# A change to a kernel

A Trainium2 kernel in Tile. Each change is traced through the code before it is run; then its result is given, and at the end why.

## The inputs

From the reference program:

~~~python
D_MODEL = 1024
BATCH = 1
SEQ = 1024
DEPTH = 2
N_A_LAYERS = (DEPTH + 1) // 2
N_B_LAYERS = DEPTH - N_A_LAYERS
HEAD_DIM = 64
N_HEADS = D_MODEL // HEAD_DIM
N_KV = 4
GQA_R = N_HEADS // N_KV
KV_DIM = N_KV * HEAD_DIM
NUM_BUCKETS = 32
MAX_DISTANCE = 2048
CMP_BLOCK = 32
CMP_STRIDE = 16
CMP_HIDDEN = 256
SEL_BLOCK = 64
SEL_TOPN = 8
SEL_Q_CHUNK = 16
FORCE_BONUS = 100.0
WIN = 256
BAND_BLOCK = 128
DILATIONS = ((128, 1), (512, 4), (2048, 16))
N_DIL = len(DILATIONS)
FFN_HIDDEN = -(-8 * D_MODEL // (3 * 256)) * 256
RMS_EPS = 1e-6
NEG_INF = -1e30
A_IN_DIM = D_MODEL + 6 * KV_DIM + 3 * N_HEADS
B_Q_DIM = N_DIL * D_MODEL
SHARED_KV_DIM = N_DIL * 2 * KV_DIM
kernel_name = "yoco_nsa_dilated_hybrid"
_drawn_inputs = setup_inputs
def setup_inputs(seed: int = 0) -> dict:
    key = jax.random.key(seed)
    ks = jax.random.split(key, 20)
    f32 = jnp.float32
    nrm = lambda k, shape, s: s * jax.random.normal(k, shape, f32)
    w = lambda k, shape, fan_in: jax.random.normal(k, shape, f32) * fan_in ** -0.5
    gain = lambda k, shape: 1.0 + 0.05 * jax.random.normal(k, shape, f32)
    cmp_in = CMP_BLOCK * HEAD_DIM
    return {
        "x": jax.random.normal(ks[0], (BATCH, SEQ, D_MODEL), f32),
        "rel_bias": nrm(ks[1], (NUM_BUCKETS, N_HEADS), 0.5),
        "norm_mix": gain(ks[2], (DEPTH, D_MODEL)),
        "norm_ffn": gain(ks[3], (DEPTH, D_MODEL)),
        "a_w_in": w(ks[4], (N_A_LAYERS, D_MODEL, A_IN_DIM), D_MODEL),
        "a_b_gate": nrm(ks[5], (N_A_LAYERS, 3 * N_HEADS), 0.1),
        "a_pe_k": nrm(ks[6], (N_A_LAYERS, CMP_BLOCK, HEAD_DIM), 0.1),
        "a_w1_k": w(ks[7], (N_A_LAYERS, cmp_in, CMP_HIDDEN), cmp_in),
        "a_w2_k": w(ks[8], (N_A_LAYERS, CMP_HIDDEN, HEAD_DIM), CMP_HIDDEN),
        "a_pe_v": nrm(ks[9], (N_A_LAYERS, CMP_BLOCK, HEAD_DIM), 0.1),
        "a_w1_v": w(ks[10], (N_A_LAYERS, cmp_in, CMP_HIDDEN), cmp_in),
        "a_w2_v": w(ks[11], (N_A_LAYERS, CMP_HIDDEN, HEAD_DIM), CMP_HIDDEN),
        "a_w_out": w(ks[12], (N_A_LAYERS, D_MODEL, D_MODEL), D_MODEL),
        "kv_norm": gain(ks[13], (D_MODEL,)),
        "kv_w": w(ks[14], (D_MODEL, SHARED_KV_DIM), D_MODEL),
        "b_w_q": w(ks[15], (N_B_LAYERS, D_MODEL, B_Q_DIM), D_MODEL),
        "b_w_out": w(ks[16], (N_B_LAYERS, D_MODEL, D_MODEL), D_MODEL),
        "ffn_w_up": w(ks[17], (DEPTH, D_MODEL, 2 * FFN_HIDDEN), D_MODEL),
        "ffn_w_down": w(ks[18], (DEPTH, FFN_HIDDEN, D_MODEL), FFN_HIDDEN),
        "final_norm": gain(ks[19], (D_MODEL,)),
    }
def setup_inputs(seed=0):
    import zlib
    import numpy as np
    out = dict(_drawn_inputs(seed))
    spreads = {}
    factors = {'norm_mix': 3.182, 'a_b_gate': 5.109, 'a_pe_k': 8.0, 'kv_norm': 5.706}
    for name, (base, spread) in spreads.items():
        noise = np.random.default_rng([zlib.crc32(name.encode()), seed]).standard_normal(out[name].shape)
        drawn = base * np.exp(spread * noise) if base else spread * noise
        out[name] = __import__('jax').numpy.asarray(drawn.astype(out[name].dtype))
    for name, factor in factors.items():
        out[name] = (out[name] * factor).astype(out[name].dtype)
    return out
~~~

## The kernel

This version passes the check below. Parts that the changes do not touch are left out, as marked.

~~~python
import math
from contextlib import ExitStack
import numpy as np
import concourse.bass as bass
import concourse.tile as tile
from concourse import mybir
from concourse._compat import with_exitstack
F32 = mybir.dt.float32
F32R = mybir.dt.float32r
BF = mybir.dt.bfloat16
AF = mybir.ActivationFunctionType
OP = mybir.AluOpType
AX = mybir.AxisListType
PS = bass.MemoryType.PSUM
DR = bass.MemoryType.DRAM
S = 1024
D = 1024
NT = S // 128
KC = D // 128
H = 16
G = 4
DH = 64
FH = 2816
NJ = FH // 128
BIG = 1e30
NS, NP = 3, 3
LA, L1, L2 = 1151, 511, 255
WA, W1, W2 = 1152, 512, 256
# ... lines 29 to 44 left out
    d1 = 255 - np.arange(L1)
# ... lines 46 to 65 left out
    def __init__(self, tag, shape, dtype, where):
        self.tag, self.shape, self.dtype = tag, shape, dtype
        self.slots = [p for p, n in where for _ in range(n)]
        self.i = 0
    def tile(self):
        k = self.i % len(self.slots)
        self.i += 1
        return self.slots[k].tile(self.shape, self.dtype, name=f"{self.tag}{k}", bufs=1)
@with_exitstack
def trunk(ctx, tc, I, out, dbg=None):
    nc = tc.nc
    def pool(c, name, side="left", space=None):
        if space is not None:
            return c.enter_context(tc.tile_pool(name=name, bufs=1, space=space,
                                                **({} if space is DR else {"reuse_waits": "tile"})))
        return c.enter_context(tc.tile_pool(name=name, bufs=1, side=side, reuse_waits="tile"))
    f32 = lambda ap: ap.bitcast(F32)
    x_in = I["x"].rearrange("b s d -> (b s) d")
    out_v = out.rearrange("b s d -> (b s) d")
    dram = pool(ctx, "dram", space=DR)
    cst = pool(ctx, "cst")
    def dump(name, ap):
        if dbg is not None and name in dbg:
            nc.sync.dma_start(dbg[name], ap)
    ident = cst.tile([128, 128], F32, name="ident")
    nc.sync.dma_start(ident, I["ident"])
    eps = cst.tile([128, 1], F32, name="eps")
    nc.vector.memset(eps, 1e-6)
    def gain(name, ap):
        t = cst.tile([128, KC], F32, name=name)
        nc.gpsimd.dma_start(t, ap.rearrange("(k p) -> p k", p=128))
        return t
    g_mix = [gain(f"gmix{i}", I["norm_mix"][i]) for i in range(2)]
    g_ffn = [gain(f"gffn{i}", I["norm_ffn"][i]) for i in range(2)]
    g_kv = gain("gkv", I["kv_norm"])
    def split(H_, L_, src, scale=None):
        if scale is None:
            nc.scalar.activation(H_, src, AF.Copy)
            nc.vector.tensor_sub(L_, src, f32(H_))
        else:
            nc.scalar.activation(H_, src, AF.Copy, scale=scale)
            nc.vector.scalar_tensor_tensor(L_, src, scale, f32(H_), op0=OP.mult, op1=OP.subtract)
    class Weights:
        def __init__(self, where):
            self.rings = [Ring(t, [128, 1024], d, [(p, n[j]) for p, n in where])
                          for j, (t, d) in enumerate((("wraw", F32), ("wh", F32R), ("wl", F32R)))]
        def load(self, src, a, n, gains=None):
            raw, wh, wl = (r.tile() for r in self.rings)
            v = lambda t: t[:, :a * n].rearrange("p (a n) -> p a n", n=n)
            self.last = nc.sync.dma_start(v(raw), src.rearrange("(a p) n -> p a n", p=128))
            if gains is not None:
                nc.gpsimd.tensor_mul(v(raw), v(raw), gains.unsqueeze(2).to_broadcast([128, a, n]))
            split(wh[:, :a * n], wl[:, :a * n], raw[:, :a * n])
# ... lines 119 to 129 stand in the diff
        ss = p.tile([128, 1], F32, name="nss", bufs=4)
        nc.scalar.activation(junk, xt, AF.Square, accum_out=ss)
        rs = p.tile([128, 1], F32, name="nrs", bufs=4)
        nc.scalar.activation(rs, ss, AF.Sqrt, bias=eps, scale=1.0 / D)
        nc.vector.reciprocal(rs, rs)
        return rs
    def norm_to_hT(p, psp, xget, gains, hH, hL):
        for hf in range(2):
            xs = []
            for t in range(4 * hf, 4 * hf + 4):
                xt = xget(t)
                xn = p.tile([128, D], F32, name="nxn", bufs=4)
                rs = row_scale(p, xt, xn)
                nc.vector.tensor_scalar(xn, xt, rs, None, op0=OP.mult)
                xs.append(xn)
            for k in range(KC):
                pt = mmtile(psp)
                for i in range(4):
                    nc.tensor.transpose(pt[:, i * 128:(i + 1) * 128], xs[i][:, k * 128:(k + 1) * 128], ident)
                split(hH[k][:, hf * 512:(hf + 1) * 512], hL[k][:, hf * 512:(hf + 1) * 512], pt,
                      None if gains is None else gains[:, k:k + 1])
    def alloc_hT(p):
        return ([p.tile([128, S], F32R, name=f"hH{k}") for k in range(KC)],
                [p.tile([128, S], F32R, name=f"hL{k}") for k in range(KC)])
    def proj_T(psp, w, hT, evac):
        (wh, wl), (hH, hL) = w, hT
        for hf in range(2):
            ps = mmtile(psp)
            tk = slice(hf * 512, (hf + 1) * 512)
            for k in range(KC):
                mm3(ps, (wh[:, k], wl[:, k]), (hH[k][:, tk], hL[k][:, tk]), k == 0, k == KC - 1)
            evac(ps, hf)
    def tok_proj(psp, ws, n, hT, tokens, evac):
        hH, hL = hT
        for t in range(NT):
            ps = mmtile(psp)
            tk = tokens(t)
            for k in range(KC):
                mm3(ps[:, :n], (hH[k][:, tk], hL[k][:, tk]), ws[k], k == 0, k == KC - 1)
            evac(t, ps)
    def wide(weights, src, n, na, gains=None):
        ws, k = [], 0
# ... lines 172 to 178 left out
    natural = lambda t: slice(t * 128, (t + 1) * 128)
    NL = LA + L1 + L2
    sA = dram.tile([H, 128 * (WA + 1)], F32, name="sA")
    sR = dram.tile([H, NL], F32, name="sR")
    s1 = dram.tile([H, 128 * (W1 + 2)], F32, name="s1")
    s2 = dram.tile([H, 128 * (W2 + 1)], F32, name="s2")
# ... lines 185 to 192 left out
        for lo in range(0, NL, 512):
# ... lines 194 to 200 left out
    def bias_skewed(t, lo, n, pitch, h, prev):
        a, r = t[:], sR[:]
        dst = bass.AP(tensor=a.tensor, offset=a.offset + h * a.ap[0][0], ap=[[a.ap[0][0], 4], [pitch, 128], [1, n]])
        src = bass.AP(tensor=r.tensor, offset=r.offset + h * NL + lo, ap=[[NL, 4], [0, 128], [1, n]])
        with after(prev):
            nc.sync.dma_start(dst, src)
# ... lines 207 to 210 left out
        ps = psp.tile([128, 512], F32, name="pt", bufs=NP)
# ... lines 212 to 218 left out
    def evac_o(p, po, dst):
        ov = po[:].rearrange("p (c e q) -> p c e q", e=2, q=128)
        tmp = p.tile([128, 2, 128], F32, name="ot", bufs=2)
        for e in range(2):
            own, oth = slice(64 * e, 64 * e + 64), slice(64 - 64 * e, 128 - 64 * e)
            nc.scalar.activation(tmp[own], ov[oth, :, e, :], AF.Copy)
            nc.vector.tensor_add(dst[own], ov[own, :, e, :], tmp[own])
    def pipelined(jobs, lag=1):
        waiting = []
        for j in jobs:
            waiting.append(j())
            if len(waiting) > lag:
                waiting.pop(0)()
        for b in waiting:
            b()
    def store_heads(dst, t, cols):
        for b in range(2):
            for z in range(2):
                nc.gpsimd.dma_start(dst(b, z)[:, cols], f32(t[z][b * 64:(b + 1) * 64]))
    qS = dram.tile([H, 128, S], F32, name="qS")
    kS = dram.tile([2, G, 2, DH, S], F32, name="kS")
# ... lines 240 to 246 stand in the diff
    vc = ares.tile([128, G, 128], F32R, name="vc")
    hctx = ExitStack()
    hT = alloc_hT(pool(hctx, "hTa", "right"))
    ppctx = ExitStack()
    psp = pool(ppctx, "pp", space=PS)
    with ExitStack() as c:
        wts = Weights([(pool(c, "pw", "right"), (3, 5, 5))])
        with ExitStack() as c2:
            np_ = pool(c2, "pn")
            def xget(t):
                xt = np_.tile([128, D], F32, name="nx", bufs=3)
                nc.sync.dma_start(xt, x_in[t * 128:(t + 1) * 128])
                return xt
            norm_to_hT(np_, psp, xget, g_mix[0], *hT)
        cctx = ExitStack()
        cp = pool(cctx, "pc")
        st = pool(c, "pst", "right")
        def evac_c(kc2, ch):
            def f(ps, hf):
                for b in range(2):
                    g = 2 * ch + b
                    src = ps[b * 64:(b + 1) * 64]
# ... lines 269 to 274 left out
        def blocks_proj(i):
            kc2 = cp.tile([128, G, S + 16], F32, name="kc2")
            nc.gpsimd.memset(kc2[:, :, S - 1:], 0.0)
            for ch in range(2):
                c0 = 1024 + 256 * i + 128 * ch
# ... lines 280 to 309 left out
                hl = cp.tile([128, 2, 256], F32R, name="hl")
# ... lines 311 to 325 left out
            def f(t, ps):
                vt = st.tile([128, G, 128], F32R, name="vt", bufs=2)
                split(vt[:, :, 0:64], vt[:, :, 64:128], ps[:, :256].rearrange("p (g d) -> p g d", d=64))
                nc.gpsimd.dma_start(vS[i, t], f32(vt))
                if i == 1:
                    nc.vector.tensor_copy(gates[:, t, :], ps[:, 256:304])
# ... lines 332 to 335 left out
        steps = compress(0, kc2, wts)
# ... lines 337 to 345 left out
        for _ in steps:
# ... lines 347 to 349 left out
            def f(ps, hf):
                t = [st.tile([128, 512], F32R, name=n, bufs=2) for n in ("sth", "stl")]
                split(*t, ps)
                store_heads(lambda b, z: kS[i, 2 * ch + b, z], t, slice(hf * 512, (hf + 1) * 512))
            return f
        def evac_q(ch):
            def f(ps, hf):
                t = [st.tile([128, 512], F32R, name=n, bufs=2) for n in ("sth", "stl")]
                split(*t, ps, -DH ** -0.5)
                store_heads(lambda b, z: qS[2 * ch + b, z * 64:(z + 1) * 64], t, slice(hf * 512, (hf + 1) * 512))
# ... lines 360 to 365 left out
        steps = compress(1, kc2, wts)
# ... lines 367 to 371 left out
        for _ in steps:
# ... lines 373 to 378 left out
        for ch in range(2, 8):
# ... lines 380 to 382 left out
    oT = pool(oT_ctx, "oTa", "right").tile([128, KC, S], F32, name="oT")
    with ExitStack() as c:
        kB = pool(c, "aB")
        wk = pool(c, "aw")
        psp = pool(c, "ap", space=PS)
# ... lines 388 to 403 left out
        def load_group(g):
            Q, T, TW = [], [], []
            K = [[rK.tile() for _ in range(2)] for _ in range(2)]
# ... lines 407 to 435 left out
        def cmp_job(g, t):
            Q, T, TW, C, K, V = grp[g]
# ... lines 438 to 478 left out
                s2_ = wk.tile([128, 16], F32, name="s2", bufs=2)
# ... lines 480 to 482 left out
                mt = psp.tile([128, 512], F32, name="pt", bufs=NP)
# ... lines 484 to 487 left out
            dg = wk.tile([128, 4], F32, name="dg", bufs=3)
# ... lines 489 to 496 left out
        def dense_job(g, t, br, hp):
            Q, T, TW, C, K, V = grp[g]
# ... lines 499 to 526 left out
            for e in range(2):
                nc.scalar.activation(P[:, e, :n], P[:, e, :n], AF.Exp, bias=mm[:, e:e + 1], scale=-1.0,
                                     accum_out=sm[:, e:e + 1])
# ... lines 530 to 533 left out
            def back():
                po = po_[g, t]
                for b0 in range(0, nb, 2):
                    bs = range(b0, min(b0 + 2, nb))
                    th, tl = transposed(wk, psp, [P[:, e, b * 128:(b + 1) * 128] for b in bs for e in range(2)], 128)
                    for i, b in enumerate(bs):
                        last = br == 1 and b == nb - 1
                        cs = slice(i * 256, (i + 1) * 256)
                        o_ = po[:, hp * 256:(hp + 1) * 256]
                        v_ = V[br - 1][:, k0 + b, :]
                        nc.tensor.matmul(o_, v_, th[:, cs], start=False, stop=False, skip_group_check=True)
                        nc.tensor.matmul(o_, v_, tl[:, cs], start=False, stop=last, skip_group_check=True)
                if br == 1 and hp == 1:
                    evac_o(wk, po, oT[:, 2 * g:2 * g + 2, tok(t)])
            return back
        def jobs():
            load_group(0)
            yield lambda: cmp_job(*units[0])
            for i, u in enumerate(units):
                if u[1] == 1 and u[0] + 1 < G:
                    load_group(u[0] + 1)
                yield lambda: dense_job(*u, 2, 0)
                if i + 1 < len(units):
                    yield lambda: cmp_job(*units[i + 1])
                yield lambda: dense_job(*u, 2, 1)
                yield lambda: dense_job(*u, 1, 0)
# ... lines 560 to 686 stand in the diff
        psp = pool(c, "bp", space=PS)
        crows = [bB.tile([128, S], F32R, name=f"crow{i}") for i in range(2)]
        rs_f = wk.tile([128, 4, 128], F32, name="rows", bufs=1)
        nc.sync.dma_start(rs_f, I["rowsel"])
        rowsel = bB.tile([128, 4, 128], F32R, name="rowsel")
        nc.vector.tensor_copy(rowsel, rs_f)
        for crow in crows:
            for a in range(2):
                nc.scalar.activation(crow[:, a * 512:(a + 1) * 512], rs_f, AF.Copy, scale=0.0)
        rQ = [Ring(f"Q{i}", [128, S], F32R, [(bB if i == 0 else bA, 4)]) for i in range(3)]
        rK = [Ring(f"K{i}", [128, S], F32R, [(bB if i == 0 else bA, 2)]) for i in range(3)]
        rV = [Ring(f"V{i}", [128, NT, 128], F32R, [(bB if i == 0 else bA, 1)]) for i in range(3)]
        rT0 = Ring("T0", [128, 256], F32, [(bB, 5)])
        rT12 = Ring("T12", [128, 384], F32, [(bA, 4), (bB, 4)])
        grp = {}
        def load(i, g):
            Q = [rQ[i].tile() for _ in range(4)]
            K = [rK[i].tile() for _ in range(2)]
            V = rV[i].tile()
# ... lines 706 to 712 left out
        def load_T12(g, e):
            T = []
# ... lines 715 to 720 left out
        def load_T0(g):
            T = []
# ... lines 723 to 731 left out
            P = wk.tile([128, 2, 384], F32, name="P", bufs=4)
# ... lines 733 to 793 left out
                px = psp.tile([128, 512], F32, name="pt", bufs=NP)
# ... lines 795 to 799 left out
            px = psp.tile([128, 512], F32, name="pt", bufs=NP)
# ... lines 801 to 805 left out
            cc = wk.tile([128, NT, 8], F32, name="cc", bufs=2)
# ... lines 807 to 820 left out
                px = psp.tile([128, 512], F32, name="pt", bufs=NP)
# ... lines 822 to 830 left out
                        px = psp.tile([128, 512], F32, name="pt", bufs=NP)
# ... lines 832 to 835 left out
        def jobs():
# ... lines 837 to 842 left out
            for g in range(G):
                grp["st", g] = (wk.tile([128, NT, 8], F32, name="st12", bufs=2),
                                wk.tile([128, NT, 8], F32, name="st0", bufs=2),
                                wk.tile([128, 2, S], F32, name="o12", bufs=2))
                for r in range(8):
# ... lines 848 to 851 left out
                    if r == 1:
                        load(0, g)
                        load_T0(g)
                merges[g] = merge(g)
                for t in range(NT):
                    for hp in range(2):
                        yield lambda: near_job(g, t, hp)
                    if t in (2, 4):
                        next(merges[g])
                    if t == 1 and g + 1 < G:
                        loads12(g + 1)
        merges = {}
        pipelined(jobs())
        for _ in merges[G - 1]:
# ... lines 866 to 882 stand in the diff
def kernel(**inputs):
    import concourse.bacc as bacc
    from concourse.bass_utils import run_bass_kernel_spmd
    nc = bacc.Bacc("TRN2", target_bir_lowering=False, num_devices=1)
    arrays, aps = {}, {}
    consts = shape_constants()
    for name in _INS + list(consts):
        a = np.ascontiguousarray(inputs[name] if name in _INS else consts[name])
        arrays[f"in_{name}_dram"] = a
        aps[name] = nc.dram_tensor(f"in_{name}_dram", a.shape, mybir.dt.from_np(a.dtype), kind="ExternalInput").ap()
    o = nc.dram_tensor("out_0_dram", (1, S, D), F32, kind="ExternalOutput").ap()
# ... lines 894 to 897 left out
~~~

## The check

Each version is built for the chip and then run in the instruction-level simulator with its race detector on. The run must end, and the outputs must be finite and agree with the reference within bounds. A version can fail by a data race, a semaphore race, a deadlock, NaN or inf, wrong values, a read of memory that it has not written, or a refusal by the build. The simulator fills memory that was never written with NaN and refuses most reads of bytes that still belong to an earlier tile. Tile gives a tile its slot at its first write; tiles of one tag take their slots in the order in which the code first writes them, while other ready work may be reordered; a deadlock over slots is found when the kernel is built.

## Change 1, to the kernel above

~~~diff
--- before.py
+++ after.py
@@ -119,11 +119,11 @@
             return v(wh), v(wl)
     def after(prev):
         return tc.issue_after(prev.ins) if prev is not None else ExitStack()
-    def mm3(ps, lhs, rhs, first, last):
+    def mm3(ps, lhs, rhs, first, last, shared=False):
         (lh, ll), (rh, rl) = lhs, rhs
-        nc.tensor.matmul(ps, lh, rh, start=first, stop=False)
-        nc.tensor.matmul(ps, lh, rl, start=False, stop=False)
-        nc.tensor.matmul(ps, ll, rh, start=False, stop=last)
+        nc.tensor.matmul(ps, lh, rh, start=first, stop=False, skip_group_check=bool(shared))
+        nc.tensor.matmul(ps, lh, rl, start=False, stop=False, skip_group_check=bool(shared))
+        nc.tensor.matmul(ps, ll, rh, start=False, stop=last, skip_group_check=bool(shared))
     def mmtile(psp):
         return psp.tile([128, 512], F32, name="mm", bufs=4)
     def row_scale(p, xt, junk):
@@ -240,7 +240,7 @@
     vS = dram.tile([2, NT, 128, G, 128], F32, name="vS")
     W = I["a_w_in"][0]
     actx, oT_ctx, kctx = ExitStack(), ExitStack(), ExitStack()
-    ares = pool(actx, "ares", "right")
+    ares = pool(actx, "ares")
     gates = ares.tile([128, NT, 48], F32, name="gates")
     kcH = ares.tile([128, G, DH], F32R, name="kcH")
     kcL = ares.tile([128, G, DH], F32R, name="kcL")
@@ -560,127 +560,500 @@
                 yield lambda: dense_job(*u, 1, 1)
         pipelined(jobs())
     kctx.close()
+    actx.close()
     dump("oT", oT)
-    def out_proj(weights, psp, hT, xr, w):
-        hH, hL = hT
-        for hf in range(2):
-            for k in range(KC):
-                tk = slice(hf * 512, (hf + 1) * 512)
-                split(hH[k][:, tk], hL[k][:, tk], oT[:, k, tk])
-        for hf in range(2):
-            ws = wide(weights, w[:, hf * 512:(hf + 1) * 512], 512, 2)
-            def evac(t, ps):
-                xs = xr[:, t, hf * 512:(hf + 1) * 512]
-                nc.vector.tensor_add(xs, xs, ps)
-            tok_proj(psp, ws, 512, hT, natural, evac)
-    def ffn(p, weights, psp, hT, xr, layer):
+    class Pairs:
+        def __init__(self, p, n):
+            self.p, self.n = p, n
+        def __call__(self, src, eng=None):
+            h, l = [self.p.tile([128, 512], F32R, name=n_, bufs=self.n) for n_ in ("ph", "pl")]
+            nc.scalar.activation(h, src, AF.Copy)
+            (eng or nc.vector).tensor_sub(l, src, f32(h))
+            return h, l
+    class Turns:
+        def __init__(self, parts):
+            self.parts, self.i = parts, 0
+        def __call__(self):
+            self.i += 1
+            return self.parts[(self.i - 1) % len(self.parts)]
+    def part(t, i):
+        return t[0][:, i * 128:(i + 1) * 128], t[1][:, i * 128:(i + 1) * 128]
+    def staged(steps):
+        run = None
+        for prep in steps:
+            nxt = prep()
+            if run is not None:
+                run()
+            run = nxt
+        run()
+    def bank_of(ps, name):
+        return ps.tile([128, 512], F32, name=name, bufs=1)
+    def rows_steps(ps, spare, pairs, tmp, blocks, xr):
+        X, tA, tB = [], [], []
+        n = len(blocks)
+        def step(ops, onX, where, sums=None, whole=False):
+            def operands(i):
+                if sums is not None:
+                    sums(i, *blocks[i])
+                return pairs(ops[0](i)), pairs(ops[1](i))
+            def prep():
+                ready = [operands(0)]
+                def run():
+                    if whole:
+                        ready.extend(operands(i) for i in range(1, n))
+                        order = [(i, t) for t in range(4) for i in range(n)]
+                    else:
+                        order = [(i, t) for i in range(n) for t in range(4)]
+                    banks = X if onX else [bank_of(ps, spare[t % len(spare)]) for t in range(4)]
+                    if onX == 1:
+                        X.extend(bank_of(ps, f"dx{t}") for t in range(4))
+                    for i, t in order:
+                        if i == len(ready):
+                            ready.append(operands(i))
+                        a, b = ready[i]
+                        mm3(banks[t], part(a, t), b, i == 0 and onX != 2, i == n - 1, onX)
+                        if i == n - 1:
+                            for r, c in where:
+                                xs = xr[:, 4 * r + t, c * 512:(c + 1) * 512]
+                                nc.vector.tensor_add(xs, xs, banks[t])
+                return run
+            return prep
+        def sums1(i, a, b):
+            (a11, a21, a12, a22), (b11, b12, b21, b22) = a, b
+            tA.append(tmp("a", i))
+            tB.append(tmp("b", i))
+            nc.gpsimd.tensor_add(tA[i], a21, a22)
+            nc.gpsimd.tensor_sub(tB[i], b12, b11)
+            nc.gpsimd.tensor_sub(a21, a11, a21)
+            nc.gpsimd.tensor_sub(b12, b22, b12)
+        def sums2(i, a, b):
+            (a11, a21, a12, a22), (b11, b12, b21, b22) = a, b
+            nc.gpsimd.tensor_sub(tA[i], tA[i], a11)
+            nc.gpsimd.tensor_sub(tB[i], b22, tB[i])
+            nc.gpsimd.tensor_sub(a12, a12, tA[i])
+            nc.gpsimd.tensor_sub(b21, b21, tB[i])
+        A = lambda j: lambda i: blocks[i][0][j]
+        B = lambda j: lambda i: blocks[i][1][j]
+        T = lambda i: tA[i], lambda i: tB[i]
+        return [step((A(0), B(0)), 1, [(0, 0)]),
+                step((A(2), B(2)), 0, [(0, 0)]),
+                step(T, 0, [(1, 1), (0, 1)], sums1),
+                step(T, 2, [(0, 1)], sums2),
+                step((A(2), B(3)), 0, [(0, 1)]),
+                step((A(1), B(1)), 2, [(1, 1)]),
+                step((A(3), B(2)), 2, [(1, 0)], whole=True)]
+    class Blocks:
+        def __init__(self):
+            self.ops = {}
+        def add(self, p, names):
+            for n in names:
+                self.ops[n] = [tuple(p.tile([128, 512], F32R, name=f"{n}{z}{i}") for z in "hl") for i in range(4)]
+        def split_own(self, name, i, src):
+            h, l = self.ops[name][i]
+            nc.scalar.activation(h, src, AF.Copy)
+            nc.vector.tensor_sub(l, src, f32(h))
+        def scaled(self, tmp, xt, dg):
+            ss = cst.tile([128, 2], F32, name="nss2", bufs=4)
+            for h in range(2):
+                xh, junk = xt[:, h * 512:(h + 1) * 512], tmp("junk")
+                if h == 0:
+                    nc.scalar.activation(junk, xh, AF.Square, accum_out=ss[:, 0:1])
+                else:
+                    nc.vector.tensor_tensor_reduce(out=junk, in0=xh, in1=xh, scale=1.0, scalar=0.0, op0=OP.mult,
+                                                   op1=OP.add, accum_out=ss[:, 1:2])
+            nc.vector.tensor_add(ss[:, 0:1], ss[:, 0:1], ss[:, 1:2])
+            nc.scalar.activation(ss[:, 0:1], ss[:, 0:1], AF.Sqrt, bias=eps, scale=1.0 / D)
+            nc.vector.reciprocal(ss[:, 0:1], ss[:, 0:1])
+            nc.vector.tensor_scalar(dg, ident, ss[:, 0:1], None, op0=OP.mult)
+        def half(self, tmp, ps, banks, xr, gains, hf, raws=None):
+            gain = lambda k: 1.0 if gains is None else gains[:, k:k + 1]
+            banks = Turns(banks)
+            if hf == 1:
+                self.b12, self.b22, self.s = raws[0:4], raws[4:8], raws[8:12]
+            def prep():
+                dgs = tmp("dg")
+                dg = [dgs[:, j * 128:(j + 1) * 128] for j in range(4)]
+                for j in range(4):
+                    self.scaled(tmp, xr[:, 4 * hf + j, :], dg[j])
+                def run():
+                    for i in range(4):
+                        for k in (i, i + 4):
+                            pt = bank_of(ps, banks())
+                            for j in range(4):
+                                nc.tensor.matmul(pt[:, j * 128:(j + 1) * 128],
+                                                 xr[:, 4 * hf + j, k * 128:(k + 1) * 128], dg[j],
+                                                 start=True, stop=True)
+                            if hf == 0:
+                                h, l = self.ops["B11" if k < 4 else "B21"][i]
+                                split(h, l, pt, None if gains is None else gain(k))
+                            else:
+                                nc.scalar.activation((self.b12, self.b22)[k // 4][i], pt, AF.Copy, scale=gain(k))
+                                if k < 4:
+                                    nc.vector.scalar_tensor_tensor(self.s[i], pt, gain(k), f32(self.ops["B11"][i][0]),
+                                                                   op0=OP.mult, op1=OP.subtract)
+                    if hf == 1:
+                        self.sums("T1")
+                return run
+            return prep
+        def sums(self, name):
+            V, P = nc.vector, nc.gpsimd
+            for i in range(4):
+                e = P if i % 2 else V
+                b12, b22, s_ = self.b12[i], self.b22[i], self.s[i]
+                src = s_
+                if name == "T1":
+                    e.tensor_sub(s_, s_, f32(self.ops["B11"][i][1]))
+                elif name == "T2":
+                    e.tensor_sub(s_, b22, s_)
+                elif name == "T3":
+                    e.tensor_sub(b12, b22, b12)
+                    src = b12
+                elif name == "T4":
+                    h, l = self.ops["B21"][i]
+                    e.tensor_sub(s_, f32(h), s_)
+                    e.tensor_add(s_, s_, f32(l))
+                else:
+                    src = b22
+                self.split_own(name, i, src)
+        def first_steps(self, steps, norm):
+            def with_sums(step, name):
+                def prep():
+                    run = step()
+                    self.sums(name)
+                    return run
+                return prep
+            need = dict(m6="T2", m7="T3", m4="T4", m3="B22")
+            out = [f if n not in need else with_sums(f, need[n]) for n, f in steps]
+            return out[:2] + [norm] + out[2:]
+    def cols_steps(ps, banks, order, pairs, tmp, ops, load, done, view=lambda x: x):
+        st = {}
+        nx, ny1, ny2 = banks
+        bank = lambda n, name: st.setdefault(n, bank_of(ps, name)) if n not in st else st[n]
+        def blk(b, a, name, first):
+            for i in range(4):
+                mm3(b, part(a, i), ops[name][i], first and i == 0, i == 3, True)
+        def m1():
+            st["W"] = load()
+            a = pairs(st["W"][0])
+            def run():
+                blk(bank("x", nx), a, "B11", True)
+                st["d0"] = tmp("d0")
+                nc.scalar.activation(st["d0"], view(st["x"][:]), AF.Copy)
+            return run
+        def m2():
+            a = pairs(st["W"][1])
+            def run():
+                y = bank_of(ps, ny1)
+                blk(y, a, "B21", True)
+                nc.vector.tensor_add(st["d0"], st["d0"], view(y[:]))
+                done(0, 0, st["d0"])
+            return run
+        def s1():
+            if "s1" not in st:
+                a11, a12, a21, a22 = st["W"]
+                st["s1"] = tmp("s1")
+                nc.gpsimd.tensor_add(st["s1"], a21, a22)
+                nc.gpsimd.tensor_sub(a21, a11, a21)
+            return st["s1"]
+        def m5():
+            a = pairs(s1())
+            def run():
+                blk(bank("y", ny2), a, "T1", True)
+            return run
+        def m6():
+            a11, a12, a21, a22 = st["W"]
+            s = s1()
+            s2 = tmp("s2") or s
+            nc.gpsimd.tensor_sub(s2, s, a11)
+            a = pairs(s2)
+            nc.gpsimd.tensor_sub(a12, a12, s2)
+            def run():
+                blk(bank("x", nx), a, "T2", False)
+                st["d1"] = tmp("d1")
+                nc.scalar.activation(st["d1"], view(st["x"][:]), AF.Copy)
+            return run
+        def m7():
+            a = pairs(st["W"][2])
+            def run():
+                blk(bank("x", nx), a, "T3", False)
+                st["c"] = tmp("c")
+                nc.scalar.activation(st["c"], view(st["x"][:]), AF.Copy)
+                nc.vector.tensor_add(st["c"], st["c"], view(st["y"][:]))
+            return run
+        def m4():
+            a = pairs(st["W"][3])
+            def run():
+                blk(bank("x", nx), a, "T4", False)
+                done(1, 0, st["x"])
+            return run
+        def m3():
+            a = pairs(st["W"][1])
+            def run():
+                blk(bank("y", ny2), a, "B22", False)
+                nc.vector.tensor_add(st["d1"], st["d1"], view(st["y"][:]))
+                done(0, 1, st["d1"])
+                done(1, 1, st["c"])
+            return run
+        fs = dict(m1=m1, m2=m2, m3=m3, m4=m4, m5=m5, m6=m6, m7=m7)
+        return [(n, fs[n]) for n in order.split()]
+    def out_proj(p, ps, xr, oT, w, norm):
+        raw = [p.tile([128, 1024], F32, name=f"ow{k}") for k in range(KC)]
+        for i in range(4):
+            for k in (i, i + 4):
+                nc.sync.dma_start(raw[k], w[k * 128:(k + 1) * 128, :])
+        lo, hi = slice(0, 512), slice(512, 1024)
+        blocks = [((oT[:, i, lo], oT[:, i, hi], oT[:, i + 4, lo], oT[:, i + 4, hi]),
+                   (raw[i][:, lo], raw[i][:, hi], raw[i + 4][:, lo], raw[i + 4][:, hi])) for i in range(4)]
+        steps = rows_steps(ps, ("dr0", "dr1", "ux", "uy"), Pairs(p, 6),
+                           lambda s, i: p.tile([128, 512], F32, name=f"t{s}{i}"), blocks, xr)
+        staged(steps[:6] + [norm] + steps[6:])
+    def ffn(p, scratch, ps, B, xr, layer):
         up, down = I["ffn_w_up"][layer], I["ffn_w_down"][layer]
-        hH, hL = hT
-        for j0 in range(0, NJ, 2):
-            uT, dw = [], []
-            for j in range(j0, j0 + 2):
-                wa = weights.load(up[:, j * 128:(j + 1) * 128], KC, 128)
-                wb = weights.load(up[:, FH + j * 128:FH + (j + 1) * 128], KC, 128)
-                halves = []
-                for hf in range(2):
-                    tk = slice(hf * 512, (hf + 1) * 512)
-                    pa, pb = mmtile(psp), mmtile(psp)
-                    for ps, (wh, wl) in ((pa, wa), (pb, wb)):
-                        for k in range(KC):
-                            mm3(ps, (wh[:, k], wl[:, k]), (hH[k][:, tk], hL[k][:, tk]), k == 0, k == KC - 1)
-                    u = p.tile([128, 512], F32, name="u", bufs=2)
-                    nc.scalar.activation(u, pa, AF.Silu)
-                    nc.vector.tensor_mul(u, u, pb)
-                    uh = p.tile([128, 512], F32R, name="uh", bufs=6)
-                    ul = p.tile([128, 512], F32R, name="ul", bufs=6)
-                    split(uh, ul, u)
-                    halves.append((uh, ul))
-                uT.append(halves)
-                dw.append(weights.load(down[j * 128:(j + 1) * 128, :], 1, 1024))
-            if layer == 0 and 2 <= j0 < 18:
-                a = ((s1, LA, L1, W1 + 2), (s2, LA + L1, L2, W2 + 1))[(j0 - 2) // 8]
-                bias_skewed(*a, (j0 - 2) // 2 % 4 * 4, weights.last)
-            for t in range(NT):
-                for hf in range(2):
-                    ps = psp.tile([128, 512], F32, name="dn", bufs=4)
-                    for i in range(2):
-                        uh, ul = uT[i][t // 4]
-                        us = slice((t % 4) * 128, (t % 4 + 1) * 128)
-                        wh, wl = dw[i]
-                        ds = slice(hf * 512, (hf + 1) * 512)
-                        mm3(ps, (uh[:, us], ul[:, us]), (wh[:, 0, ds], wl[:, 0, ds]), i == 0, i == 1)
-                    xs = xr[:, t, hf * 512:(hf + 1) * 512]
-                    nc.vector.tensor_add(xs, xs, ps)
+        pairs = Pairs(p, 5)
+        own = lambda n, bufs=1: p.tile([128, 512], F32, name=n, bufs=bufs)
+        wu, ut = Turns(scratch[0:7]), Turns(scratch[7:13])
+        misc = dict(c=scratch[13], s1=scratch[14], dg=scratch[13], s2=None)
+        wd = Turns([p.tile([128, 512], F32, name=f"wd{i}")[:] for i in range(3)] + scratch[15:])
+        raws = [own("ta")[:], own("tb")[:]] + scratch[5:7] + wd.parts + scratch[9:13]
+        raw = {}
+        def load_up(j, q):
+            t = wu()
+            r, c = q % 2 * 512, q // 2 * FH + j * 128
+            nc.sync.dma_start(t.rearrange("p (a n) -> p a n", n=128),
+                              up[r:r + 512, c:c + 128].rearrange("(a p) n -> p a n", p=128))
+            raw.setdefault(j, []).append(t)
+        def load_down(j):
+            w = []
+            for k in (j, j + 1):
+                for c in range(2):
+                    w.append(wd())
+                    last = nc.sync.dma_start(w[-1], down[k * 128:(k + 1) * 128, c * 512:(c + 1) * 512])
+            return w, last
+        def hidden(j, u):
+            def load():
+                if j + 1 < NJ:
+                    for q in range(3 if j else 1):
+                        load_up(j + 1, q)
+                return raw[j]
+            def tmp(n):
+                if n in ("d0", "d1"):
+                    u.append(ut())
+                    return u[-1]
+                return misc[n]
+            def done(a, r, C):
+                t = u[base + r]
+                if a == 0:
+                    nc.scalar.activation(t, C, AF.Silu)
+                else:
+                    nc.vector.tensor_mul(t, t, C)
+            base = 2 * (j % 2)
+            steps = cols_steps(ps, ("ux", "uy", "uy"), "m1 m2 m5 m6 m7 m4 m3", pairs, tmp, B.ops, load, done)
+            def m4(f=steps[5][1]):
+                if j + 1 < NJ:
+                    for q in range(3 if j else 1, 4):
+                        load_up(j + 1, q)
+                return f()
+            steps[5] = "m4", m4
+            return steps
+        def down_steps(j, u):
+            st = {}
+            def first():
+                w, last = load_down(j)
+                if layer == 0 and 2 <= j < 18:
+                    a = ((s1, LA, L1, W1 + 2), (s2, LA + L1, L2, W2 + 1))[(j - 2) // 8]
+                    bias_skewed(*a, (j - 2) // 2 % 4 * 4, last)
+                st["s"] = rows_steps(ps, ("dr0", "dr1"), pairs, lambda s, i: own("t" + s), [(tuple(u), tuple(w))], xr)
+                st["s"].insert(4, st["s"].pop(5))
+                return st["s"][0]()
+            return [first] + [lambda i=i: st["s"][i]() for i in range(1, 7)]
+        for q in range(4):
+            load_up(0, q)
+        seq, prev = [], []
+        for j in range(0, NJ, 2):
+            u = []
+            us = [hidden(j, u), hidden(j + 1, u)]
+            if j == 0:
+                norm = B.half(lambda n: misc["s1" if n == "junk" else n], ps, ("dr0", "dr1", "dx0", "dx1"), xr,
+                              g_ffn[layer], 1, raws)
+                us[0] = [("", f) for f in B.first_steps(us[0], norm)]
+            for i, (n, f) in enumerate(us[0] + us[1]):
+                seq.append(f)
+                if i % 2 and prev:
+                    seq.append(prev.pop(0))
+            seq += prev
+            prev = down_steps(j, u)
+        staged(seq)
+        def last(pz, after_tile, norm):
+            pairs = Pairs(pz, 8)
+            w = [pairs(t) for t in load_down(NJ - 2)[0]]
+            banks = Turns(["dx0", "dx1", "dx2", "dx3"])
+            run = None
+            for hf in range(2):
+                a = [pairs(u[hf]), pairs(u[2 + hf])]
+                if hf == 1 and norm is not None:
+                    run = norm()
+                for t in range(4):
+                    if t == 2 and run is not None:
+                        run()
+                    for c in range(2):
+                        bank = bank_of(ps, banks())
+                        for k in range(2):
+                            mm3(bank, part(a[k], t), w[2 * k + c], k == 0, k == 1)
+                        xs = xr[:, 4 * hf + t, c * 512:(c + 1) * 512]
+                        nc.vector.tensor_add(xs, xs, bank)
+                    after_tile(4 * hf + t)
+        return last
     xS = dram.tile([S, D], F32, name="xS")
     qB = dram.tile([3, H, 128, S], F32, name="qB")
     kBs = dram.tile([3, G, 2, DH, S], F32, name="kBs")
     vBs = dram.tile([3, NT, 128, G, 128], F32, name="vBs")
-    def mix_out_ffn(layer, w, x_src, close_oT, tail):
-        c = ExitStack()
-        with ExitStack() as cw:
-            weights = Weights([(pool(cw, "fw0"), (2, 2, 2)), (pool(cw, "fw1"), (1, 4, 3))])
-            cx = ExitStack()
-            xr = pool(cx, "fx").tile([128, NT, D], F32, name="xr")
-            np_ = pool(cx, "fn")
+    second = ("T1", "T2", "T3", "T4", "B22")
+    def dense(layer, w, x_src, oT, tail):
+        lo, hi = slice(0, 512), slice(512, 1024)
+        scratch = [oT[:, 4 * b + i, h] for h in (lo, hi) for b in range(2) for i in range(4)]
+        with ExitStack() as c:
+            xr = pool(c, "fx").tile([128, NT, D], F32, name="xr")
             for t in range(NT):
                 nc.sync.dma_start(xr[:, t, :], x_src[t * 128:(t + 1) * 128])
-            with ExitStack() as cp:
-                psp = pool(cp, "fps", space=PS)
-                with ExitStack() as c2:
-                    out_proj(weights, psp, alloc_hT(pool(c2, "fo")), xr, w)
-                close_oT()
-                dump(f"x{layer}a", xr)
-                hctx = ExitStack()
-                hT = alloc_hT(pool(hctx, "fh", "right"))
-                norm_to_hT(np_, psp, lambda t: xr[:, t, :], g_ffn[layer], *hT)
-                with ExitStack() as c2:
-                    ffn(pool(c2, "fu"), weights, psp, hT, xr, layer)
-                dump(f"x{layer}b", xr)
-                return tail(weights, cw, cx, hctx, psp, np_, hT, xr)
-    bctx = ExitStack()
-    def project_B(weights, cw, cx, hctx, psp, np_, hT, xr):
-        for t in range(NT):
-            nc.gpsimd.dma_start(xS[t * 128:(t + 1) * 128], xr[:, t, :])
-        norm_to_hT(np_, psp, lambda t: xr[:, t, :], None, *hT)
-        cx.close()
-        st = pool(hctx, "bst", "right")
-        def permuted(m, scale, dst):
-            t = [st.tile([128, S], F32R, name=n, bufs=2) for n in ("sth", "stl")]
-            def f(ps, hf):
-                n = 512 // m
-                v = lambda a: a[:].rearrange("p (r j) -> p r j", r=m)[:, :, hf * n:(hf + 1) * n]
-                split(v(t[0]), v(t[1]), ps[:].rearrange("p (j r) -> p r j", r=m), scale)
-                if hf == 1:
-                    store_heads(dst, t, slice(0, S))
-            return f
-        kvw = I["kv_w"]
-        orders = (natural, lambda t: slice(512 * (t % 2) + t // 2, 512 * (t % 2) + 512, 4), lambda t: slice(t, S, 8))
-        for i, m in ((1, 4), (2, 8), (0, 1)):
-            for ch in range(2):
-                proj_T(psp, weights.load(kvw[:, i * 512 + ch * 128:i * 512 + (ch + 1) * 128], KC, 128, g_kv), hT,
-                       permuted(m, None, lambda b, z: kBs[i, 2 * ch + b, z]))
-            def evac(t, ps):
-                vt = st.tile([128, G, 128], F32R, name="vt", bufs=3)
-                split(vt[:, :, 0:64], vt[:, :, 64:128], ps[:, :256].rearrange("p (g d) -> p g d", d=64))
-                nc.gpsimd.dma_start(vBs[i, t], f32(vt))
-            tok_proj(psp, wide(weights, kvw[:, i * 512 + 256:i * 512 + 512], 256, 4, g_kv), 256, hT, orders[i], evac)
-        cw.close()
-        wq = Weights([(pool(hctx, "bwq", "right"), (2, 4, 4))])
-        pools = pool(bctx, "bA")
+            ps = pool(c, "fps", space=PS)
+            B = Blocks()
+            B.add(pool(c, "fb", "right"), ("B11", "B21"))
+            with ExitStack() as c2:
+                p = pool(c2, "fo")
+                out_proj(p, ps, xr, oT, w, B.half(lambda n: p.tile([128, 512], F32, name=n), ps,
+                                                  ("dr0", "dr1", "ux", "uy"), xr, g_ffn[layer], 0))
+            dump(f"x{layer}a", xr)
+            with ExitStack() as cu:
+                p = pool(cu, "fu")
+                with ExitStack() as ch:
+                    B.add(pool(ch, "fb2", "right"), second)
+                    last = ffn(p, scratch, ps, B, xr, layer)
+                with ExitStack() as ch:
+                    pz = pool(ch, "fz", "right")
+                    begin, finish = tail
+                    last(pz, *begin(pz, ps, B, xr))
+            dump(f"x{layer}b", xr)
+            finish(c, ps, B, xr, scratch)
+    def begin_B(p, ps, B, xr):
+        keep = lambda t: nc.gpsimd.dma_start(xS[t * 128:(t + 1) * 128], xr[:, t, :])
+        return keep, B.half(lambda n: p.tile([128, 512], F32, name=n), ps, ("dr0", "dr1", "ux", "uy"), xr, None, 0)
+    def project_B(c, ps, B, xr, scratch):
+        B.add(pool(c, "fb2", "right"), second)
+        p = pool(c, "bq")
+        pairs = Pairs(p, 5)
+        held = dict(d00=scratch[13], d01=scratch[14], x1=scratch[15])
+        own = lambda n: held[n] if n in held else p.tile([128, 512], F32, name=n)[:]
+        wu, vts = Turns(scratch[0:10]), Turns(scratch[10:13])
+        chunk = Turns([xr[:, k:k + 2, :] for k in (0, 4, 6, 2)])
+        raws = scratch[8:13] + [scratch[14], scratch[15], own("nr")] + [xr[:, k, h * 512:(h + 1) * 512]
+                                                                        for k in (2, 3) for h in range(2)]
+        kvw, wq = I["kv_w"], I["b_w_q"][0]
+        jobs = []
+        for i in (1, 2, 0):
+            jobs.append(("k", i, 0, kvw, 512 * i, g_kv))
+            jobs.append(("v", i, 0, kvw, 512 * i + 256, g_kv))
         for g in range(G):
-            for i, m in ((1, 8), (2, 8), (0, 1)):
-                for ch in (2 * g, 2 * g + 1):
-                    c0 = i * 1024 + ch * 128
-                    proj_T(psp, wq.load(I["b_w_q"][0][:, c0:c0 + 128], KC, 128, g_mix[1]), hT,
-                           permuted(m, -DH ** -0.5, lambda b, z: qB[i, 2 * ch + b, z * 64:(z + 1) * 64]))
-        hctx.close()
-        return pools
-    def out_close():
-        oT_ctx.close()
-        actx.close()
-    bA = mix_out_ffn(0, I["a_w_out"][0], x_in, out_close, project_B)
-    oT_ctx = ExitStack()
+            for i in (1, 2, 0):
+                jobs.append(("q", i, g, wq, 1024 * i + 256 * g, g_mix[1]))
+        raw = {}
+        def load(n):
+            kind, i, g, w, c0, gains = jobs[n]
+            raw[n] = []
+            for q in range(4):
+                t = wu()
+                v = t.rearrange("p (a n) -> p a n", n=128)
+                k, cc = q % 2 * 4, c0 + q // 2 * 128
+                nc.sync.dma_start(v, w[k * 128:(k + 4) * 128, cc:cc + 128].rearrange("(a p) n -> p a n", p=128))
+                nc.gpsimd.tensor_mul(v, v, gains[:, k:k + 4].unsqueeze(2).to_broadcast([128, 4, 128]))
+                raw[n].append(t)
+        def rows_out(n):
+            kind, i, g, w, c0, gains = jobs[n]
+            m = 8 if i == 2 or kind == "q" and i == 1 else (4 if i == 1 else 1)
+            scale = -DH ** -0.5 if kind == "q" else None
+            out = {}
+            def done(a, r, C):
+                if a not in out:
+                    t = chunk()
+                    out[a] = t[:, 0, :].bitcast(F32R), t[:, 1, :].bitcast(F32R)
+                t = out[a]
+                k = 512 // m
+                v = lambda x: x.rearrange("p (r j) -> p r j", r=m)[:, :, r * k:(r + 1) * k]
+                split(v(t[0]), v(t[1]), C[:].rearrange("p (j r) -> p r j", r=m), scale)
+                if r == 1:
+                    for b in range(2):
+                        for z in range(2):
+                            dst = qB[i, 4 * g + 2 * a + b, z * 64:(z + 1) * 64] if kind == "q" else \
+                                kBs[i, 2 * a + b, z]
+                            nc.gpsimd.dma_start(dst, f32(t[z][b * 64:(b + 1) * 64]))
+            return done
+        def tokens_out(n):
+            i = jobs[n][1]
+            got = {}
+            def done(a, r, C):
+                got[a, r] = C
+                if (a, r) == (1, 0):
+                    got[a, r] = (place if i == 2 else lambda x: x)(own("x1"))
+                    nc.scalar.activation(got[a, r], view_of(n)(C[:]), AF.Copy)
+                if (a, r) != (1, 1):
+                    return
+                banks = Turns(["dx0", "dx1", "dx2", "dx3"])
+                for t in range(NT):
+                    if i == 0:
+                        hf, cols = t // 4, lambda x: x[:, (t % 4) * 128:(t % 4 + 1) * 128]
+                    elif i == 1:
+                        hf, cols = t % 2, lambda x: x[:, t // 2:512:4]
+                    else:
+                        hf = t % 2
+                        cols = lambda x: x.rearrange("p j r -> p r j")[:, t - hf:t - hf + 2, :] \
+                            .rearrange("p r j -> p (r j)")
+                    pt = bank_of(ps, banks())
+                    for s in range(2):
+                        nc.tensor.transpose(pt[:, s * 128:(s + 1) * 128], cols(got[s, hf]), ident)
+                    vt = vts().bitcast(F32R).rearrange("p (g d) -> p g d", d=128)
+                    split(vt[:, :, 0:64], vt[:, :, 64:128], pt[:, :256].rearrange("p (g d) -> p g d", d=64))
+                    if i < 2:
+                        nc.gpsimd.dma_start(vBs[i, t], f32(vt))
+                    else:
+                        for s in range(2):
+                            nc.gpsimd.dma_start(vBs[i, t - hf + s, hf * 64:(hf + 1) * 64],
+                                                f32(vt[s * 64:(s + 1) * 64]))
+            return done
+        def view_of(n):
+            return (lambda x: x.rearrange("p (j r) -> p j r", r=8)) if jobs[n][:2] == ("v", 2) else (lambda x: x)
+        place = lambda x: x.rearrange("p (r j) -> p j r", r=8)
+        def tmp_of(n):
+            def tmp(name):
+                t = own(name + str(n % 2) if name == "d0" else name)
+                return place(t) if jobs[n][:2] == ("v", 2) and name in ("d0", "d1", "c") else t
+            return tmp
+        load(0)
+        seq, end = [], []
+        for n in range(len(jobs)):
+            def first(n=n):
+                return raw[n]
+            done = tokens_out(n) if jobs[n][0] == "v" else rows_out(n)
+            s = cols_steps(ps, (("ux", "uy")[n % 2], "dr0", "dr1"),
+                           "m1 m2 m6 m5 m7 m4 m3" if n else "m1 m2 m5 m6 m7 m4 m3", pairs, tmp_of(n), B.ops,
+                           first, done, view_of(n))
+            def third(f=s[2][1], n=n):
+                if n + 1 < len(jobs):
+                    load(n + 1)
+                return f()
+            s[2] = s[2][0], third
+            if n == 0:
+                norm = B.half(lambda name: own("s2" if name == "junk" else "c"), ps, ("dr0", "dr1", "dx0", "dx1"), xr,
+                              None, 1, raws)
+                seq += B.first_steps(s, norm)
+            else:
+                fs = [f for _, f in s]
+                seq += fs[:2] + end + fs[2:5]
+                end = fs[5:]
+        staged(seq + end)
+    dense(0, I["a_w_out"][0], x_in, oT, (begin_B, project_B))
+    oT_ctx.close()
+    oT_ctx, bctx = ExitStack(), ExitStack()
     oT = pool(oT_ctx, "oTb", "right").tile([128, KC, S], F32, name="oTb")
+    bA = pool(bctx, "bA", "right")
     with ExitStack() as c:
         bB = pool(c, "bB")
         wk = pool(c, "bw")
@@ -866,17 +1239,18 @@
             pass
     bctx.close()
     dump("oTb", oT)
-    def final(weights, cw, cx, hctx, psp, np_, hT, xr):
-        gb = np_.tile([128, D], F32, name="gb")
+    def begin_final(p, ps, B, xr):
+        gb = p.tile([128, D], F32, name="gb")
         nc.gpsimd.dma_start(gb, I["final_norm"].unsqueeze(0).to_broadcast([128, D]))
-        for t in range(NT):
-            o_ = np_.tile([128, D], F32, name="nxn", bufs=4)
-            rs = row_scale(np_, xr[:, t, :], o_)
-            nc.vector.scalar_tensor_tensor(o_, xr[:, t, :], rs, gb, op0=OP.mult, op1=OP.mult)
+        def tile_done(t):
+            xt = xr[:, t, :]
+            o_ = p.tile([128, D], F32, name="nxn", bufs=2)
+            rs = row_scale(p, xt, o_)
+            nc.vector.scalar_tensor_tensor(o_, xt, rs, gb, op0=OP.mult, op1=OP.mult)
             nc.sync.dma_start(out_v[t * 128:(t + 1) * 128], o_)
-        cx.close()
-        hctx.close()
-    mix_out_ffn(1, I["b_w_out"][0], xS, oT_ctx.close, final)
+        return tile_done, None
+    dense(1, I["b_w_out"][0], xS, oT, (begin_final, lambda *a: None))
+    oT_ctx.close()
 _INS = ["x", "rel_bias", "norm_mix", "norm_ffn", "a_w_in", "a_b_gate", "a_pe_k", "a_w1_k", "a_w2_k", "a_pe_v",
         "a_w1_v", "a_w2_v", "a_w_out", "kv_norm", "kv_w", "b_w_q", "b_w_out", "ffn_w_up", "ffn_w_down",
         "final_norm"]
~~~

### Trace

**Step 1. Hunks in order.**
- `mm3` gains `shared`, which sets `skip_group_check`.
- `ares` moves to the left side.
- `actx.close()` follows `kctx.close()`. `out_proj`, `ffn` and `project_B` become Winograd products (`rows_steps`, `cols_steps`, `Blocks`), with PSUM tags dx0-3, dr0, dr1, ux, uy. `oT` halves become `scratch[0..15]`, and `xr` slices become `chunk`.
- `bA` moves right. `final` becomes `begin_final`, called through `dense`.

**Step 2. Pool sides.** Does the `ares` move break stack order? `ares` sits on the left above `cst`. `kctx` already closed under a live right-hand `oTa`, and `actx` closes next. Its pool line is left out, but the close order is last-in first-out. `bA` lies above `oTb` on the right and closes first.

**Step 3. Space in `ffn`.** fx 32768, oT 32768, fb 2·4·2·2048 = 32768, fb2 81920. fu holds pairs 10·2048 = 20480, wd 6144 and ta/tb 4096. The sum is 210944. `cst` adds ident 512, eps 32, gains 160 and nss2 128, giving 211776 against about 212,800. In `project_B`, bq holds 20480 plus s1, s2, d1, c, nr (10240), so the sum repeats. `fo` is 76 KiB and totals about 172 KiB. PSUM has eight one-bank tags. All fit on the printed lines.

**Step 4. `rows_steps` algebra.** A = (a11,a21,a12,a22), B = (b11,b12,b21,b22). Step 0 leaves P1 in X and in C11; step 1 adds a12·b21. Step 2 gives P5 = (a21+a22)(b12-b11) to C22 and C12. Step 3 adds P6 to X, so P1+P6 goes to C12. Step 4 is (a12-S2)·b22 into C12. Step 5 adds (a11-a21)(b22-b12) to X and goes to C22. Step 6 adds a22(b21-T2) and goes to C21. Each matches Winograd. `first` is `i == 0 and onX != 2`, so only step 0 clears the X bits; each X tile owns its bank, which meets the zero-region rule of the Trainium skill's PSUM page.

**Step 5. Prep before run.** `staged` preps the next step before running the present one. Does `sums2(0)`, made before step 2's run, spoil `sums1(1..3)`? It touches index 0 only, whose pairs are already copied. Norm half 0 preps after step 4 ran, when C11 and C12 are complete.

**Step 6. Slots in the last `out_proj` step.** `whole=True` needs eight `ph` tiles with `Pairs(p, 6)`. Operand 3 waits for operand 0's slots, read by matmuls (0,t), t = 0..3. In code order (3,0) precedes (0,1). Is this a cycle? The matmuls (0,1), (0,2), (0,3) write other X banks and need nothing from operand 3. The scheduler may issue them while (3,0) is not ready; then operand 0 is released. No dependency cycle exists, though this rests on reordering.

**Step 7. `cols_steps`.** W = (a11,a12,a21,a22) from q = 0..3 (k half, then gate/up). x: P1, +P6 (d1 copy), +P7 (c = x+y with y = P5), +P4 to C21. y then gains S4·B22, and d1+y = C12. That is correct in both orders: with m6 before m5, `s2` is its own tile, so S1 survives. With `s2=None`, m5 has already copied S1.

**Step 8. Norm half 1.** T1 = b12-B11 (h, then l), T2 = b22-T1, T3 = b22-b12, T4 = B21-T2. m6's prep calls `sums("T2")` after the norm's run has split T1, by the order m1 m2 norm m5 m6. The four diagonal matmuls of one bank each use `start=True` on disjoint columns and accumulate nothing afterwards.

**Step 9. FFN scratch.** `wu` has slots 0-6. Job 0 holds 0-3, slot 4 loads in m1, and 5, 6, 0 load at m4. b12[2..3] sit in 5 and 6 and end at m7's T3, before m4; a11 in slot 0 ends at m6. Job 1's m1 takes 1, 2, 3 after job 0's m3. In a middle trip, job 2's m1 takes 5, 6, 0, while raw[2] is in 1-4.
`ut` has slots 7-12. Pair P takes four, and P+1 takes the two others and then P's u[0], u[1]. The write to P's u[0] is m1's run at i = 7, after D3's prep, whose `sums2` reads a11. u[1] is rewritten in m6's run at i = 10, after D4's prep read A(1), thanks to `insert(4, pop(5))`. That closes by exactly one step. b22 in the wd slots ends at m3 of job 0, before the first `load_down`. The last pair (j = 20) is handled by `last`, with four w pairs plus four a pairs in 8 slots.

**Step 10. PSUM reuse in the FFN.** `rows_steps` makes four bank tiles over dr0, dr1. With n = 1, tile 0 is written and read before tile 2's first write, when the slot is taken. In the staged sequence ux and uy belong to the hidden steps alone; y of m2 is consumed before m5 writes.

**Step 11. `project_B` aliases.** Raws are scratch 8-12, 14, 15, nr and xr rows 2-3 in halves: twelve. Job 1's m1 writes d01 = scratch 14 after job 0's m3 prep took B22. `load(2)` takes 8, 9, 0, 1, also later. chunk 0 (xr 0-1) is written at m2's run; the norm reads rows 4-7 only, and `keep` stored rows 0-7 earlier through tracked accesses. Chunk 1 (rows 4-5) comes at m4, after the norm ran. Chunk 3 (rows 2-3) comes in job 2. At the end, fs[:2] of job n+1 precede m4 and m3 of n, and d0 and x alternate by parity.

**Step 12. Permutations.** m = 4, 8, 1 for k and 8, 8, 1 for q, as removed. V with i = 2: t pairs r = t-hf, t-hf+1, 64 tokens each, land at `hf * 64` of `vBs[2, r]`, equal to `slice(t, S, 8)`. Query head `4*g + 2*a + b` equals 2·ch+b.

**Step 13. Operands.** The gpsimd sums touch SBUF only. The PSUM reads are on ScalarE and VectorE with one PSUM input each. F32R operands are written as F32R tiles. `tensor_tensor_reduce` reads two SBUF inputs from partition 0; its builder rules are not printed. `bias_skewed` gets j = 2..16, all eight calls, and `last` is the DMA it follows.

**Step 14. Weighing.** No fault was found. The riskiest access is the rewrite of P's u[0] by the next pair's m1, closed by D3's prep being called before that run. Residual risks are the six-slot `ph` ring, the margin of about 1,000 bytes and the new VectorE reduce. The forecast is a pass.

Verdict before the run: it passes the check (chance of passing: 79 in 100).

### Result

The version passed the check.

## Why change 1 passed

A near version read memory that it had not written, or went out of bounds:

~~~text
RuntimeError: Attempt to read data for sbuf tensor nr_16262 (id: 2530) accessed memory that's potentially conflicting with
  - wd0_10846 (line 816, id: 1844)
~~~

From that version to this one:

~~~diff
--- before.py
+++ after.py
@@ -864,4 +864,5 @@
                     bias_skewed(*a, (j - 2) // 2 % 4 * 4, last)
                 st["s"] = rows_steps(ps, ("dr0", "dr1"), pairs, lambda s, i: own("t" + s), [(tuple(u), tuple(w))], xr)
+                st["s"].insert(4, st["s"].pop(5))
                 return st["s"][0]()
             return [first] + [lambda i=i: st["s"][i]() for i in range(1, 7)]
@@ -1032,11 +1033,12 @@
                 return raw[n]
             done = tokens_out(n) if jobs[n][0] == "v" else rows_out(n)
-            s = cols_steps(ps, (("ux", "uy")[n % 2], "dr0", "dr1"), "m1 m2 m6 m5 m7 m4 m3", pairs, tmp_of(n), B.ops,
+            s = cols_steps(ps, (("ux", "uy")[n % 2], "dr0", "dr1"),
+                           "m1 m2 m6 m5 m7 m4 m3" if n else "m1 m2 m5 m6 m7 m4 m3", pairs, tmp_of(n), B.ops,
                            first, done, view_of(n))
-            def m6(f=s[2][1], n=n):
+            def third(f=s[2][1], n=n):
                 if n + 1 < len(jobs):
                     load(n + 1)
                 return f()
-            s[2] = "m6", m6
+            s[2] = s[2][0], third
             if n == 0:
                 norm = B.half(lambda name: own("s2" if name == "junk" else "c"), ps, ("dr0", "dr1", "dx0", "dx1"), xr,
~~~

The easiest break is the first job of `project_B`. `staged` calls `nxt = prep()` before the previous `run()`, so whatever follows `norm` in `first_steps` is prepared before the norm's run has filled `raws`. `with_sums` calls `self.sums(name)` inside a prep, and "T2" does `e.tensor_sub(s_, b22, s_)`.

The order `"m1 m2 m5 m6 m7 m4 m3"` for `n == 0` puts m5 there. m5 is not a key of `need`; its T1 comes from the norm's own run and is used only in m5's run. m6's prep then follows the norm's run.

The near version used "m1 m2 m6 m5 m7 m4 m3" for every job, so T2 was traced before `nc.scalar.activation((self.b12, self.b22)[k // 4][i], pt, ...)`. `b22[3]` is `own("nr")`, a new tile not yet written, and the message names bytes still belonging to `wd0`. The other raws lie in `scratch` or `xr`, already written tiles, so only `nr` could be refused this way.

The other differing line, `st["s"].insert(4, st["s"].pop(5))`, lets the A(1) step read P's `u[1]` before the next pair's m6 run rewrites it. Its absence would likely give wrong values; not run alone.

The deciding rule, a write traced before its read, comes from the code; the message shows the refusal.

On a chip. No chip run of this version is shown, and a pass in the simulator leaves that open.

The trace in hindsight. The forecast was right. Step 8 decided it: "m6's prep calls sums("T2") after the norm's run has split T1", though it never tied this to job 0 of `project_B` or to `nr`. Step 9 closed the `u[1]` reuse by the `insert(4, pop(5))` line.

Recounted: 210944 + 832 = 211776, margin about 1,000; twelve raws; slots 8, 9, 0, 1 for `load(2)`.

Step 2 rested on a left-out pool line, step 6 on the scheduler's reordering, step 13 on unprinted rules of `tensor_tensor_reduce`. The pass settles all three for the build and simulator, and the space margin too.

To carry over. When a software pipeline prepares the next step before running the current one, check that the step placed right after a producer reads nothing in its prep for which it needs the value that the producer writes in its run. Repeat this for each caller that chooses its own step order.
